# A change to a kernel

A Trainium2 kernel in raw Bass. Each change is traced through the code before it is run; then its result is given, and at the end why.

## The inputs

From the reference program:

~~~python
D_MODEL = 1024
BATCH = 1
SEQ = 512
DEPTH = 2
DEC_BATCH = 8
DEC_SEQ = 4
PAST_LEN = 4096
PAGE_SIZE = 128
MIX_WIDTH = D_MODEL
HEAD_DIM = 64
A_HEADS = 4
A_WIDTH = A_HEADS * HEAD_DIM
A_CHUNK = 128
B_GROUPS = 4
B_WIDTH = MIX_WIDTH // 4
CONV_W = 3
C_HEADS = 8
C_WIDTH = C_HEADS * HEAD_DIM
RET_CHUNK = 128
ROPE_BASE = 10000.0
D_FF = -(-8 * D_MODEL // (3 * 256)) * 256
IN_COLS = 2 * A_WIDTH + 3 * B_WIDTH + 4 * C_WIDTH
EPS = 1e-6
kernel_name = 'hybrid_gmlp_shortconv_retention_step'
_drawn_inputs = setup_inputs
def setup_inputs(seed: int = 0) -> dict:
    key = jax.random.key(seed)
    ks = jax.random.split(key, 24)
    nrm = jax.random.normal
    f32 = jnp.float32
    return {
        'x_prompt': nrm(ks[0], (BATCH, SEQ, D_MODEL), f32),
        'x_sample': nrm(ks[1], (DEC_BATCH, DEC_SEQ, D_MODEL), f32),
        'state_ret': nrm(ks[2], (DEPTH, DEC_BATCH, C_HEADS, HEAD_DIM, HEAD_DIM), f32),
        'state_conv': nrm(ks[3], (DEPTH, DEC_BATCH, CONV_W - 1, B_WIDTH), f32),
        'w_in': nrm(ks[4], (DEPTH, D_MODEL, IN_COLS), f32) * D_MODEL ** -0.5,
        'w_out': nrm(ks[5], (DEPTH, MIX_WIDTH, D_MODEL), f32) * MIX_WIDTH ** -0.5,
        'w_s': nrm(ks[6], (DEPTH, A_HEADS, A_CHUNK, A_CHUNK), f32) * A_CHUNK ** -0.5,
        'b_s': 1.0 + 0.1 * nrm(ks[7], (DEPTH, A_HEADS, A_CHUNK), f32),
        'ln_g': 1.0 + 0.05 * nrm(ks[8], (DEPTH, A_WIDTH), f32),
        'ln_b': 0.02 * nrm(ks[9], (DEPTH, A_WIDTH), f32),
        'conv_w': nrm(ks[10], (DEPTH, CONV_W, B_WIDTH), f32) * CONV_W ** -0.5,
        'g_pre_mix': 1.0 + 0.05 * nrm(ks[11], (DEPTH, D_MODEL), f32),
        'g_post_mix': 1.0 + 0.05 * nrm(ks[12], (DEPTH, D_MODEL), f32),
        'g_pre_ffn': 1.0 + 0.05 * nrm(ks[13], (DEPTH, D_MODEL), f32),
        'g_post_ffn': 1.0 + 0.05 * nrm(ks[14], (DEPTH, D_MODEL), f32),
        'w_gate': nrm(ks[15], (DEPTH, D_MODEL, D_FF), f32) * D_MODEL ** -0.5,
        'w_up': nrm(ks[16], (DEPTH, D_MODEL, D_FF), f32) * D_MODEL ** -0.5,
        'w_down': nrm(ks[17], (DEPTH, D_FF, D_MODEL), f32) * D_FF ** -0.5,
    }
def setup_inputs(seed=0):
    import zlib
    import numpy as np
    out = dict(_drawn_inputs(seed))
    spreads = {}
    factors = {'ln_b': 2.877}
    for name, (base, spread) in spreads.items():
        noise = np.random.default_rng([zlib.crc32(name.encode()), seed]).standard_normal(out[name].shape)
        drawn = base * np.exp(spread * noise) if base else spread * noise
        out[name] = __import__('jax').numpy.asarray(drawn.astype(out[name].dtype))
    for name, factor in factors.items():
        out[name] = (out[name] * factor).astype(out[name].dtype)
    return out
~~~

## The kernel

This version passes the check below. Parts that the changes do not touch are left out, as marked.

~~~python
from contextlib import ExitStack
import numpy as np
import concourse.bass as bass
from concourse import mybir
F32 = mybir.dt.float32
F32R = mybir.dt.float32r
ACT = mybir.ActivationFunctionType
ALU = mybir.AluOpType
P = 128
DEPTH, D, FF = 2, 1024, 2816
SEQ, DB, DS = 512, 8, 4
NS = DB * DS
T = SEQ + NS
H2 = T // 2
CH = 128
NC = SEQ // CH
PARTS = [(0, CH), (CH, CH), (2 * CH, H2 - 2 * CH), (H2, 3 * CH - H2), (3 * CH, CH), (SEQ, NS)]
PART_BANKS = [(0, 1), (2, 3), (4, 5), (2, 3), (6, 7), (5, 5)]
EARLY, SAMPLES = 3, 5
HEADS, HD, AHEADS = 8, 64, 4
# ... lines 21 to 32 left out
        for pair, ks in enumerate(3 * [[4, 4, 4, 4, 4, 2]] + [[2, 2, 2, 2, 4, 4, 4, 2]])
# ... lines 34 to 56 left out
SUM_ORDER = [1, 2, 3, 4]
LEAD = 2
TASKS_AFTER = {
    4: ["setup_weights"], 5: ["setup_rows"], 6: ["turn_k0", "turn_k1"], 7: ["turn_k2", "turn_k3"],
    8: ["turn_v0", "turn_v1"], 9: ["turn_v2"], 10: ["turn_v3"], 13: ["scores0"], 14: ["turn_av"],
    15: ["turn_av_s"], 16: ["chunk0"], 17: ["mix_tokens", "norm_o0"], 18: ["chunk1"],
    19: ["mix_tokens_s", "norm_o1"], 20: ["chunk2"], 21: ["norm_o2"], 22: ["chunk3"],
    23: ["attend_s", "norm_o3"], 24: ["norm_o4", "state_s0"], 25: ["state_s1"],
}
Y_ORDER = [[(0, 0), (0, 1), (1, 0), (1, 1), (2, 0), (3, 0), (2, 1), (3, 1)],
           [(0, 0), (0, 1), (1, 0), (1, 1), (2, 0), (2, 1), (3, 0), (3, 1)]]
def y_count(norm, pair, half):
    return 8 * norm + Y_ORDER[norm].index((pair, half)) + 1
def u2_count(m):
    return 5 * m if m else 1
def c21_count(m):
    return 5 * m + 6 if m + 1 < GROUPS else 5 * m + 5
def add_count(norm, pair, half):
# ... lines 75 to 80 stand in the diff
BY_SCALAR, BY_VECTOR = [0, 1, 2, 3, 4, 5, 6, 8], [7, 9]
OUT_LAST = {2: 0, 3: 1}
G_PRE_MIX, G_POST_MIX, G_PRE_FFN, G_POST_FFN, CONV = 0, 8, 16, 24, 32
NPRM = 38
C_ID, C_BLK, C_CDEC, C_CDECS, C_KDEC, C_KDECS, C_BMASK, C_REP = 0, 128, 256, 260, 264, 272, 280, 288
N_CONST = 320
T_DM, T_DMS, T_COS, T_SIN, T_QD, T_QDS, T_TRIL, T_TRILS = 0, 1024, 1280, 1824, 2368, 2880, 2912, 3040
N_TAB = 3072
def tables():
    f = np.float32
    log_g = np.log(1.0 - 2.0 ** (-5.0 - np.arange(HEADS)))
    scale = HD ** -0.5
    c = np.zeros((P, N_CONST), f)
    c[:, C_ID:C_ID + P] = np.eye(P)
    c[:, C_BLK:C_BLK + P] = np.kron(np.eye(2), np.full((HD, HD), 1.0 / HD))
    part_head = np.arange(P) // HD
    for hp in range(HP):
        c[:, C_CDEC + hp] = np.exp(log_g[2 * hp + part_head] * CH)
# ... lines 99 to 108 left out
    order = sorted(range(HEADS), key=by_parity)
    t[:, T_DM:T_DM + 1024] = dm[order].transpose(1, 0, 2).reshape(P, -1)
# ... lines 111 to 113 left out
    t[:NS, T_DMS:T_DMS + 256] = dms[order].transpose(1, 0, 2).reshape(NS, -1)
    half = HD // 2
# ... lines 116 to 133 left out
        self.sem, self.per, self.n = sem, per_layer, 0
    def at(self, layer, n):
        return layer * self.per + n
# ... lines 137 to 142 left out
def build(nc, x_prompt, x_sample, state_ret, state_conv, w_in, w_out, w_s, b_s, ln_g, ln_b, conv_w,
          g_pre_mix, g_post_mix, g_pre_ffn, g_post_ffn, w_gate, w_up, w_down, const, table,
          y_prompt, y_sample, ret_prompt, ret_sample, conv_prompt, conv_sample, chunkv_sample):
    ctx = ExitStack()
    with ctx:
        at = [(nc.sbuf_base + 31) // 32 * 32]
        def sb(name, shape, dt=F32, where=None):
            size = 4 * int(np.prod(shape[1:]))
            if where is None:
                where = at[0]
                at[0] += (size + 31) // 32 * 32
            buf = nc.alloc_sbuf_tensor_at(name, shape, dt, offset=where)
            place[name] = where
            return buf
        place = {}
        cst = sb("cst", [P, N_CONST])
        x = sb("x", [P, KT, T])
        prm_all = sb("prm_all", [P, DEPTH * NPRM])
# ... lines 161 to 171 stand in the diff
        mix0 = at[0]
        block_size, half_size, tile_size = 4 * 4 * 128, 4 * 4 * H2, 4 * T
        ring0 = (nc.sbuf_usable_end - 16 * block_size) // 32 * 32
        f0 = (ring0 - FT * tile_size) // 32 * 32
        t_at = [mix0 + 2 * half_size * i for i in range(3)] + [place["h_hi"] + 2 * half_size * i for i in range(4)]
        pre0 = mix0 + 6 * half_size
        extra0 = mix0 + FT * tile_size
        group0 = [pre0, ring0]
        assert pre0 + 16 * block_size <= f0 and extra0 + 4 * block_size <= f0
        slot_size, mixed0 = 4 * block_size, extra0 + 4 * block_size
        raw_at = ([ring0 + 2 * block_size * s for s in range(RING)] + [pre0 + A21_AT * block_size, extra0]
                  + [mixed0 + 2 * block_size * i for i in range(3)]
                  + [mixed0, mixed0 + slot_size, extra0 - slot_size])
        hi_at = ([ring0 + 2 * block_size * (RING + s) for s in range(RING)] + [pre0, extra0 + 2 * block_size]
                 + [mix0 + 2 * block_size * i for i in range(3)]
                 + [at_ + 2 * block_size for at_ in raw_at[RING + 5:]])
        raw_at.append(f0 + 4 * tile_size)
        hi_at.append(raw_at[-1] + block_size)
# ... lines 190 to 200 left out
        t_val = [sb(f"t_val{i}", [P, 4, H2], F32, t_at[i]) for i in range(7)]
        t_lo = [sb(f"t_lo{i}", [P, 4, H2], F32R, t_at[i]) for i in range(7)]
        t_hi = [sb(f"t_hi{i}", [P, 4, H2], F32R, t_at[i] + half_size) for i in range(7)]
        b12 = sb("b12", [P, 4, H2], F32, t_at[A22T4] + half_size)
# ... lines 205 to 208 left out
        kept = [sb(f"kept{i}", [P, H2], F32, place["evac1"] + H2 * 4 * i) for i in range(2)]
        u2 = [sb(f"u2_{i}", [P, H2], F32, where) for i, where in enumerate((place["evac1"] + H2 * 8, place["r_post"]))]
        u4 = sb("u4", [P, H2], F32, place["evac1"] + H2 * 12)
        qo = sb("qo", [P, HP, T])
        c_lo = sb("c_lo", [P, HP, T], F32R, place["qo"])
        sg = sb("sg", [P, HP, T])
        c_hi = sb("c_hi", [P, HP, T], F32R, place["sg"])
        a_u = sb("a_u", [P, 2, T])
        a_lo = sb("a_lo", [P, 2, T], F32R, place["a_u"])
        b_b = sb("b_b", [P, 2, T])
        b_lo = sb("b_lo", [P, 2, T], F32R, place["b_b"])
# ... lines 220 to 224 left out
        qd = sb("qd", [P, HP, CH], F32, place["r_post"])
        rn = sb("rn", [P, 2, HP, CH], F32, place["acc"])
        qds = sb("qds", [P, HP, 2, DB, DS])
        probs = sb("probs", [P, 2, HEADS, CH])
        ws_in = sb("ws_in", [P, AHEADS, CH], F32, place["probs"])
        vexp = sb("vexp", [NS, 4, DB, HD], F32, place["probs"])
        z_p = sb("z_p", [P, 2, SEQ + 2], F32, place["sg"])
        z_s = sb("z_s", [P, 2, DB, DS + 2], F32, place["sg"] + 4 * 2 * (SEQ + 2) + 16)
        z_last = sb("z_last", [P, 2, 2 + 2 * DB])
        vn = sb("vn", [P, NC + 1, AW])
        sc_in = sb("sc_in", [2 * DB, BW], F32, place["vn"] + 2560)
# ... lines 236 to 238 left out
        z_rows = sb("z_rows", [2 + 2 * DB, BW], F32, place["ws_t"])
# ... lines 240 to 242 left out
        probs_s = sb("probs_s", [NS, HEADS, NS], F32, place["ln"])
# ... lines 244 to 247 left out
        at[0] = mix0 + 6 * block_size
        xrow = sb("xrow", [P, len(PARTS), D])
        ident = cst[:, C_ID:C_ID + P]
        ps = ctx.enter_context(nc.psum_tensor("ps", [P, 8, 512], F32))
        def sem(name):
            return ctx.enter_context(nc.semaphore(name))
        def signal(name, per=0):
            return Signal(sem(name), per)
        w_landed = [sem(f"w_landed{s}") for s in range(SLOTS)]
        w_hi_made = [sem(f"w_hi_made{s}") for s in range(SLOTS)]
        w_lo_made = [sem(f"w_lo_made{s}") for s in range(SLOTS)]
        w_used = [sem(f"w_used{s}") for s in range(SLOTS)]
        x_landed = [sem(f"x_landed{c}") for c in range(len(PARTS))]
        const_landed, prm_landed = sem("const_landed"), sem("prm_landed")
        eps_set = sem("eps_set")
        waits_carried = sem("waits_carried")
        turned_in, first_tiles_in, last_tiles_in = sem("turned_in"), sem("first_tiles_in"), sem("last_tiles_in")
        prm_turned = sem("prm_turned")
        final_turned, final_out, final_out_vec = sem("final_turned"), sem("final_out"), sem("final_out_vec")
        mix_free = sem("mix_free")
        tables_landed = signal("tables_landed", 16 * 16)
        z_zeroed = signal("z_zeroed", 1)
        stored = signal("stored", 16 * 12)
        h_hi_made = signal("h_hi_made", 2 * 16)
        h_lo_made = signal("h_lo_made", 2 * 16)
# ... lines 273 to 278 stand in the diff
        post_acc = signal("post_acc", 2 * 8)
        y_made = signal("y_made", 2 * 16)
        post_sum = signal("post_sum", 2 * 2)
        post_root = signal("post_root", 2 * 2)
        r_post_made = signal("r_post_made", 2 * 2)
        x_updated = signal("x_updated", 2 * 8)
        win_done, win_out = signal("win_done", N_WIN // 2), signal("win_out", N_WIN)
        wide_done = signal("wide_done", 8)
        gate_done, gate_out = signal("gate_done", PLAIN), signal("gate_out", 2 * PLAIN)
        up_done, up_out = signal("up_done", PLAIN), signal("up_out", 2 * PLAIN)
        silu_made, f_made = signal("silu_made", 2 * PLAIN), signal("f_made", 22)
        f_hi_made, f_lo_made = signal("f_hi_made", 11), signal("f_lo_made", 11)
        scaled_x, t_made = signal("scaled_x", 16), signal("t_made", 8)
        t_hi_made, t_lo_made = signal("t_hi_made", 7), signal("t_lo_made", 7)
        blocks_landed = [signal(f"blocks_landed{b}", 16 * 3 * GROUPS // 2) for b in range(2)]
        a12_landed = [signal(f"a12_landed{b}", 16 * GROUPS // 2) for b in range(2)]
        s_made, s_hi_made, s_lo_made = signal("s_made", 4 * GROUPS), signal("s_hi_made", 7 * GROUPS), signal("s_lo_made", 7 * GROUPS)
        product_done = [signal(f"product_done{b}", 7 * GROUPS // 2) for b in range(2)]
# ... lines 297 to 318 left out
        def cols(half):
            return slice(H2 * half, H2 * half + H2)
        def bank_pair(group, half):
            return ps[:, 4 * group + 2 * half:4 * group + 2 * half + 2, 0:H2]
        def load_part(eng, n):
            t0, m = PARTS[n]
            src = x_prompt[0, t0:t0 + m, :] if n != SAMPLES else x_sample.rearrange("b t d -> (b t) d")
            eng.dma_start(xrow[0:m, n, :], src).then_inc(x_landed[n], 16)
        def rows_out(eng, n, copy, done):
            c, kq = OUTPUTS[n]
            eng.wait_ge(final_turned, n + 1)
            copy(xrow[0:rows_of(c), c, 512 * kq:512 * kq + 512], ps[0:rows_of(c), output_bank(n), :])\
               .then_inc(done, 1)
        def output_bank(n):
            return [0, 1, 4, 5, 2, 3, 6, 7][n % 8]
        def turned_x(n, kq, copy):
            t0, m = PARTS[n]
            return copy(x[:, 4 * kq:4 * kq + 4, t0:t0 + m],
# ... lines 337 to 342 stand in the diff
            e, h = [((1, 0), (0, 0), (1, 1)), ((0, 1), (1, 0), (0, 0))][half][pair - 1]
            return E[e][:, :, cols(h)]
        def alone(eng):
            eng.sem_inc(waits_carried, 1)
        def product(eng, layer, m, i):
            done = product_done[m % 2]
            eng.wait_ge(done.sem, done.at(layer, 7 * (m // 2) + i + 1))
        def place_free(eng, layer, m, i, slot):
            if m >= 2:
                product(eng, layer, m - 2, i)
            elif m == 1:
                eng.wait_ge(w_used[slot], USES[slot] * layer + PLAIN_USES[slot] + 1)
        def banks_of(m):
            return 4 * (m % 2), 4 * (m % 2) + 1, 4 * (m % 2) + 2
        def pair_done(eng, layer, half, done, n, pos):
            if half == 0:
                eng.wait_ge(done.sem, done.at(layer, n))
            else:
# ... lines 361 to 363 left out
        def gain_of(layer, gain, k):
            at_ = DEPTH * gain + KT * layer + k
            return prm_all[:, at_:at_ + 1]
        def tap_of(layer, n):
            at_ = DEPTH * CONV + (NPRM - CONV) * layer + n
            return prm_all[:, at_:at_ + 1]
        @block.sync
        def _(sp):
# ... lines 372 to 381 left out
            for l in range(DEPTH):
# ... lines 383 to 426 left out
                for n, (c, k0, nk) in enumerate(DOWN):
# ... lines 428 to 431 left out
                    elif n == 5:
                        product(sp, l, GROUPS - 2, A22T4)
                    elif n == 1:
                        sp.wait_ge(s_lo_made.sem, s_lo_made.at(l, 7 * GROUPS))
                        product(sp, l, GROUPS - 1, S2T2)
                    elif NTH[DOWN0 + n] == PLAIN_USES[s]:
# ... lines 438 to 442 left out
                if l + 1 < DEPTH:
                    for u in (3, 0, 1, 2):
                        win_in(l + 1, u)
            for n, (c, kq) in enumerate(OUTPUTS):
                order, done = (BY_SCALAR, final_out) if n in BY_SCALAR else (BY_VECTOR, final_out_vec)
                sp.wait_ge(done, order.index(n) + 1)
# ... lines 449 to 453 left out
        def _(pool):
            pool.memset(ones[:], 1.0).then_inc(eps_set, 1)
            pool.memset(eps[:], EPS).then_inc(eps_set, 1)
            for l in range(DEPTH):
# ... lines 458 to 498 left out
        def _(pe):
# ... lines 500 to 502 left out
            def unit_half(layer, pos, ks, source, group, half, first, last, done=None,
# ... lines 504 to 508 left out
                for i, k in enumerate(ks):
# ... lines 510 to 516 left out
                    for ct in range(2):
                        out = ps[:, 4 * group + 2 * half + ct, 0:H2]
                        wh, wl = (w[s][:, i, P * ct:P * ct + P] for w in (w_hi, w_lo))
                        pe.matmul(out, wh, hi[:, cols(half)], start=begins, stop=False)
                        pe.matmul(out, wl, hi[:, cols(half)], start=False, stop=False)
                        mm = pe.matmul(out, wh, lo[:, cols(half)], start=False, stop=ends)
                if half:
                    mm.then_inc(w_used[s], 1)
                elif done is not None:
                    mm.then_inc(done.sem, 1)
            def unit(layer, pos, ks, source, group, first, last, done=None, before_half=lambda half: None):
                for half in range(2):
                    before_half(half)
                    unit_half(layer, pos, ks, source, group, half, first, last, done)
            def from_h(k):
                return h_hi[:, k, :], h_lo[:, k, :]
            def from_g(k):
                return g_hi[:, k, :], g_lo[:, k, :]
            def from_mix(k):
                if k < 2:
                    return ab_hi[:, k, :], a_lo[:, k, :]
                if k < 4:
                    return ab_hi[:, k, :], b_lo[:, k - 2, :]
                return c_hi[:, k - 4, :], c_lo[:, k - 4, :]
            def from_f(k):
# ... lines 542 to 548 stand in the diff
                m = PARTS[n][1]
                for k in range(KT):
                    at_ = m * (k if n == SAMPLES else k % 4)
                    tr = transpose(ps[:, PART_BANKS[n][k // 4], at_:at_ + m],
                                   xrow[0:m, n, P * k:P * k + P], ident[0:m, 0:m])
                tr.then_inc(turned_in, 1)
            def late_parts():
                pe.wait_ge(first_tiles_in, EARLY)
                pe.wait_ge(last_tiles_in, EARLY)
                for n in range(EARLY, len(PARTS)):
                    turn_part(n)
            def normed_units(layer, norm, pos, dones, out, sum_last=lambda: None, behind_first=lambda: None):
                for half in range(2):
                    for i in range(4):
                        def h_ready(k):
                            n = 16 * norm + 8 * half + k + 1
                            pe.wait_ge(h_hi_made.sem, h_hi_made.at(layer, n))
                            pe.wait_ge(h_lo_made.sem, h_lo_made.at(layer, n))
                        if (layer, norm, half, i) == (0, 0, 0, 2):
                            pe.wait_ge(last_tiles_in, len(PARTS))
                        if half and i == 2:
                            pe.wait_ge(pre_root.sem, pre_root.at(layer, 2 * norm + 1))
                        kh = i % 2
                        unit_half(layer, pos + i, range(4 * kh, 4 * kh + 4), from_g if norm else from_h, i // 2, half, kh == 0, kh == 1,
                                  dones[i // 2] if kh else None, h_ready if i < 2 else (lambda k: None))
                        if half == 0 and i == 0:
                            behind_first()
                            sum_last()
                        if (half, i) == ((0, 2) if norm else (1, 0)):
                            sum_squares(layer, pre_acc, 8 * norm + 4, pre_sum, 6, 0)
                pe.wait_ge(*out)
                sum_squares(layer, pre_acc, 8 * norm + 8, pre_sum, 4, 1)
            def post_sums(layer, norm, half):
                sum_squares(layer, post_acc, add_count(norm, 4, half), post_sum, 3 * half, half)
            def idle_products(n):
# ... lines 584 to 597 stand in the diff
                    ins.then_inc(mix_pe.sem, 1)
                    task[0] += 1
                def after(signal, n):
                    pe.wait_ge(signal.sem, signal.at(l, n))
                def setup_weights():
                    pe.wait_ge(tables_landed.sem, tables_landed.at(l, 16 * 16))
                    pe.wait_ge(win_out.sem, win_out.at(l, 4))
                    for h in range(AHEADS):
                        tr = transpose(ps[:, 4, P * h:P * h + P], ws_in[:, h, :], ident)
                    task_done(tr)
                def setup_rows():
                    after(spatial_made, 1)
                    for hp in range(2):
                        transpose(ps[:, 7, 256 + 2 * DB * hp:256 + 2 * DB * (hp + 1)],
                                  sc_in[:, P * hp:P * hp + P], ident[0:2 * DB, 0:2 * DB])
                    first = ws_t[0:DS, :, 0:DS].rearrange("p h (o t) -> p h o t", o=1)
                    task_done(pe.matmul(ps[0:NS, 6, 0:AHEADS * NS].rearrange("p (h b t) -> p h b t", h=AHEADS, t=DS),
                                        cst[0:DS, C_REP:C_REP + NS], over(first, [DS, AHEADS, DB, DS]),
                                        start=True, stop=True))
                def turn(src, bank, dst_c, rows_bank, free):
                    free()
                    for c in range(NC):
                        transpose(ps[:, bank, P * c:P * c + P], src[:, P * c:P * c + P], ident)
# ... lines 621 to 749 left out
                def chunk_step(c):
                    def run():
# ... lines 752 to 754 left out
                        elif c == 1:
                            after(mixed_read, 1)
                        elif c == 2:
# ... lines 758 to 775 left out
                for u in range(N_WIN):
# ... lines 777 to 785 left out
                    elif u >= 4:
# ... lines 787 to 828 left out
                def multiply(m, i):
# ... lines 830 to 838 left out
                    elif i == A11B11:
# ... lines 840 to 843 left out
                    elif i == S2T2:
                        after(c_sums, 5 * (m - 2) + 4)
                    elif i == S3T3:
# ... lines 847 to 849 left out
                    elif i == S1T1:
                        after(c_sums, u2_count(m))
                    elif i == S4B22:
                        after(c_sums, 5 * m + 2)
                    elif i == A22T4:
                        after(c_sums, 5 * m + 3)
                    bank = {A11B11: xb, A12B21: xb, S2T2: yb, S1T1: yb, S4B22: yb, S3T3: vb, A22T4: vb}[i]
                    out = ps[:, bank, 0:H2]
# ... lines 858 to 897 left out
                if l == DEPTH - 1:
                    post_sums(l, 1, 1)
            for n, (c, kq) in enumerate(OUTPUTS):
                if n in (0, 4, 7):
                    pe.wait_ge(x_updated.sem, x_updated.at(DEPTH - 1, {0: 12, 4: 14, 7: 16}[n]))
# ... lines 903 to 909 left out
        def _(act):
            load_part(act, 0)
            for i, g in enumerate((g_pre_mix, g_post_mix, g_pre_ffn, g_post_ffn)):
                act.dma_start(prow[8 * DEPTH * i:8 * DEPTH * (i + 1), :],
                              g.rearrange("l (t p) -> (l t) p", p=P)).then_inc(prm_landed, 16)
            act.dma_start(prow[DEPTH * CONV:, :],
# ... lines 916 to 926 left out
            for l in range(DEPTH):
                def after(signal, n):
                    act.wait_ge(signal.sem, signal.at(l, n))
                def pre_half(ly, norm, half, updated, pairs=range(4), splits=()):
                    gain = G_PRE_FFN if norm else G_PRE_MIX
                    for pair in pairs:
                        updated(pair)
                        for ct in range(2):
                            k = 2 * pair + ct
                            act.activation((g_hi if norm else h_hi)[:, k, cols(half)], x[:, k, cols(half)], ACT.Copy,
                                           scale=gain_of(ly, gain, k)).then_inc(h_hi_made.sem, 1)
                        if pair in splits:
                            split(ly, pair)
                        if half and pair >= 2:
                            act.wait_ge(pre_acc.sem, pre_acc.at(ly, 8 * norm + pair - 1))
                        act.activation(square_room(half, pair), x[:, 2 * pair:2 * pair + 2, cols(half)],
                                       ACT.Square).then_inc(pre_sq.sem, 1)
                def pass_on(norm, half, pairs):
                    ly = l + norm
                    if ly < DEPTH:
                        pre_half(ly, 1 - norm, half, lambda pair: act.wait_ge(
# ... lines 948 to 950 left out
                def pre_root_half(norm, half):
                    act.wait_ge(pre_sum.sem, pre_sum.at(l, 2 * norm + half + 1))
                    act.activation(r_pre[:, 0, cols(half)], ps[:, 6 - 2 * half, 0:H2], ACT.Sqrt,
                                   bias=eps[:, 0:1], scale=1.0 / D).then_inc(pre_root.sem, 1)
                def post_half(norm, pair, gain, pos, half):
# ... lines 956 to 959 left out
                    if pair >= 2:
                        act.wait_ge(post_acc.sem, post_acc.at(l, add_count(norm, pair - 1, half)))
                    squares = acc if pair == 0 else E[0]
                    act.activation(squares[:, :, cols(half)], bank_pair(group, half), ACT.Square)\
                       .then_inc(post_sq.sem, 1)
                    for ct in range(2):
                        k = 2 * pair + ct
                        act.activation(y[:, k, cols(half)], ps[:, 4 * group + 2 * half + ct, 0:H2], ACT.Copy,
                                       scale=gain_of(l, gain, k)).then_inc(y_made.sem, 1)
                def post_root_half(norm, half):
                    act.wait_ge(post_sum.sem, post_sum.at(l, 2 * norm + half + 1))
                    act.activation(r_post[:, 0, cols(half)], ps[:, 3 * half, 0:H2], ACT.Sqrt,
# ... lines 972 to 984 left out
                def swap(pair, n):
# ... lines 986 to 988 left out
                    for qd_ in range(4):
                        to = 32 * (qd_ ^ 1)
                        ins = act.activation(acc[to:to + 32], E[pair % 2][32 * qd_:32 * qd_ + 32], ACT.Copy)
# ... lines 992 to 1109 left out
                def high_part(m, i):
# ... lines 1111 to 1114 left out
                    elif i == A12B21:
# ... lines 1116 to 1121 left out
                def ffn_pair(j, first):
# ... lines 1123 to 1127 left out
                    elif j + 1 < PLAIN:
                        split(l, FFN0 + 4 * j + 2)
                        split(l, FFN0 + 4 * j + 3)
                    if j == 1:
                        after(gate_done, 1)
                        for half in range(2):
                            for k in range(KT):
                                to = ((t_val[A11B11], t_val[A12B21]), (b12, t_val[S4B22]))[half][k // 4]
                                act.activation(to[:, k % 4, :], x[:, k, cols(half)], ACT.Copy,
                                               scale=gain_of(l, G_PRE_FFN, k)).then_inc(scaled_x.sem, 1)
                    for half in range(2):
                        act.wait_ge(gate_out.sem, gate_out.at(l, j * 2 + half + 1 + 2))
                        act.activation(E[1][:, :, cols(half)], E[0][:, :, cols(half)], ACT.Silu)\
# ... lines 1141 to 1159 left out
                def keep_p1(m):
# ... lines 1161 to 1165 left out
                    act.activation(kept[m % 2][:], ps[:, banks_of(m)[0], 0:H2], ACT.Copy).then_inc(p1_kept.sem, 1)
                silued = E[0][:].rearrange("p c t -> p (c t)")
                def silu_first(m):
                    product(act, l, m, A12B21)
                    after(f_made, 2 * (PLAIN + m // 2))
                    act.activation(silued[:, 0:H2], ps[:, banks_of(m)[0], 0:H2], ACT.Silu).then_inc(silu_c.sem, 1)
                def silu_rest(m):
                    after(c_sums, c21_count(m))
                    act.activation(silued[:, H2:], silued[:, H2:], ACT.Silu).then_inc(silu_c.sem, 1)
# ... lines 1175 to 1207 left out
                for n, (pair, k0, nk) in enumerate(DOWN):
# ... lines 1209 to 1214 left out
                    if l + 1 < DEPTH and n + LEAD == N_DOWN - 1:
# ... lines 1216 to 1222 left out
                    elif k0 + nk == FT:
                        for half in range(2):
                            post_half(1, pair, G_POST_FFN, DOWN0 + n, half)
            act.wait_ge(stored.sem, stored.at(DEPTH, 0))
# ... lines 1227 to 1229 left out
        def _(vec):
            vec.sem_inc(gate_out.sem, 2)
            vec.sem_inc(up_out.sem, 2)
            def split(layer, pos, nk=4):
                s = SLOT[pos]
                vec.wait_ge(w_hi_made[s], USES[s] * layer + NTH[pos] + 1)
                vec.tensor_tensor(w_lo[s][:, 0:nk, :], w_raw[s][:, 0:nk, :], w_hi[s][:, 0:nk, :], ALU.subtract)\
# ... lines 1237 to 1243 left out
            vec.tensor_copy(prm_all[:], ps[:, 7, 0:DEPTH * NPRM]).then_inc(prm_turned, 1)
            def recip_post(layer, n, y_made_by, half):
                vec.wait_ge(post_root.sem, post_root.at(layer, n))
                vec.reciprocal(r_post[:, 0, cols(half)], r_post[:, 0, cols(half)]).then_inc(r_post_made.sem, 1)
                vec.wait_ge(r_post_made.sem, r_post_made.at(layer, n))
                vec.wait_ge(y_made.sem, y_made.at(layer, 2 * y_made_by) + 8)
            def update(layer, half, between=lambda pair: None):
                def pair_of(buf, pair):
                    return buf[:, 2 * pair:2 * pair + 2, cols(half)]
                def scale(pair):
                    yy = pair_of(y, pair)
                    return vec_own.mark(vec.tensor_tensor(yy, yy, over(r_post[:, :, cols(half)], [P, 2, H2]),
                                                          ALU.mult))
                scaled = scale(0)
                for pair in range(4):
                    vec.wait_ge(vec_own.sem, vec_own.at(layer, scaled))
                    vec.tensor_tensor(pair_of(x, pair), pair_of(x, pair), pair_of(y, pair), ALU.add)\
                       .then_inc(x_updated.sem, 1)
                    if pair < 3:
                        scaled = scale(pair + 1)
                    between(pair)
            for l in range(DEPTH):
                vec_own.n = 0
                def after(signal, n):
                    vec.wait_ge(signal.sem, signal.at(l, n))
                def then(ins):
                    after(vec_own, vec_own.mark(ins))
                def low_tiles(ly, norm, half, pair):
                    gain = G_PRE_FFN if norm else G_PRE_MIX
                    for k in (2 * pair, 2 * pair + 1):
                        vec.wait_ge(h_hi_made.sem, h_hi_made.at(ly, 16 * norm + 8 * half + k + 1))
                        hi, lo = (g_hi, g_lo) if norm else (h_hi, h_lo)
# ... lines 1276 to 1284 stand in the diff
                        n = 8 * norm + 4 * half + pair
                        vec.wait_ge(pre_sq.sem, pre_sq.at(ly, 8 * norm + 4 * half + pair + 1))
                        if pair > 1:
# ... lines 1288 to 1294 stand in the diff
                    vec.wait_ge(r_pre_made.sem, r_pre_made.at(l, 2 * norm + half + 1))
                def scaled_out(dst, group, half, out, done, n, pos):
                    pair_done(vec, l, half, done, n, pos)
                    vec.tensor_tensor(dst[:, :, cols(half)], bank_pair(group, half),
                                      over(r_pre[:, :, cols(half)], [P, 2, H2]), ALU.mult).then_inc(out.sem, 1)
                def post_add(norm, pair, half):
                    vec.wait_ge(post_sq.sem, post_sq.at(l, y_count(norm, pair, half)))
                    if pair > 1:
# ... lines 1303 to 1310 stand in the diff
                        post_add(0, 2, 0)
                    post_add(norm, 3, 0)
                    recip_post(l, 2 * norm + 1, y_count(norm, 3, 0), 0)
                    def first_half(pair):
                        if pair == 1 and norm == 0:
                            post_add(0, 2, 1)
                        if pair == 3:
                            post_add(norm, 3, 1)
                        if ly < DEPTH:
                            low_tiles(ly, pre, 0, pair)
                    update(l, 0, first_half)
                    if norm and ly < DEPTH:
                        vec.sem_inc(mix_free, 1)
                    if ly < DEPTH:
                        add_squares(ly, pre, 0)
                    recip_post(l, 2 * norm + 2, y_count(norm, 3, 1), 1)
                    update(l, 1, lambda pair: low_tiles(ly, pre, 1, pair) if ly < DEPTH else None)
                    if ly < DEPTH:
                        add_squares(ly, pre, 1)
# ... lines 1330 to 1348 left out
                def rope(pair, n, dst):
# ... lines 1350 to 1355 left out
                    then(vec.tensor_tensor(acc[:], acc[:], sin, ALU.mult))
                    vec.tensor_tensor(out, out, acc[:], ALU.add).then_inc(roped.sem, 1)
# ... lines 1358 to 1380 left out
                def state_out(c):
# ... lines 1382 to 1387 left out
                    vec.tensor_tensor(st_p[:], st_p[:], upd, ALU.add).then_inc(state_made.sem, 1)
# ... lines 1389 to 1405 left out
                def norm_rows(chunks, src, m, n):
# ... lines 1407 to 1409 left out
                    for c in chunks:
                        ins = vec.tensor_scalar(vn[0:m, c, :], src(c), mv[0:m, c, 0:1], rstd[0:m, c:c + 1],
                                                ALU.subtract, ALU.mult)
# ... lines 1413 to 1416 left out
                    vec.tensor_tensor(vn[0:m, part, :], vn[0:m, part, :], over(ln[0:m, 1:2, :], shape), ALU.add)\
# ... lines 1418 to 1425 left out
                def state_s_out(r, banks):
                    for i, hp in enumerate((2 * r, 2 * r + 1)):
                        ins = vec.scalar_tensor_tensor(
                            st_s[:, hp].rearrange("p b e -> p (b e)"), st_s[:, hp].rearrange("p b e -> p (b e)"),
                            cst[:, C_CDECS + hp:C_CDECS + hp + 1], ps[:, banks[i], 0:512], ALU.mult, ALU.add)
# ... lines 1431 to 1433 left out
                for u in range(2, N_WIN):
# ... lines 1435 to 1443 left out
                    elif kh:
# ... lines 1445 to 1499 left out
                    if u == 17:
                        after(mix_pe, TASK["mix_tokens"])
                        mixed = ps[:, 4:6, :].rearrange("p h (c i) -> p h c i", c=NC)
                        for hp in range(2):
                            ins = vec.tensor_tensor(E[1][:, hp, 0:SEQ].rearrange("p (c i) -> p c i", c=NC),
                                                    mixed[:, hp], over(bs[:, hp:hp + 1, :], [P, NC, CH]), ALU.add)
# ... lines 1506 to 1509 left out
                    if u == 19:
                        after(mix_pe, TASK["mix_tokens_s"])
                        for hp in range(2):
                            ins = vec.tensor_tensor(E[0][:, hp, 0:NS].rearrange("p (b t) -> p b t", t=DS),
                                                    ps[:, 4, NS * hp:NS * hp + NS].rearrange("p (b t) -> p b t", t=DS),
                                                    over(bs[:, hp:hp + 1, 0:DS], [P, DB, DS]), ALU.add)
# ... lines 1516 to 1520 left out
                        vec.tensor_tensor(a_lo[:], a_u[:], ab_hi[:, 0:2, :], ALU.subtract)\
                           .then_inc(ab_lo_made.sem, 1)
                    if u == 21:
# ... lines 1524 to 1540 left out
                        for tap in range(3):
                            for ct in range(2):
# ... lines 1543 to 1546 left out
                                for o, z in pairs:
                                    if tap == 0:
                                        ins = vec.tensor_scalar(o, z, w, None, ALU.mult)
                                    else:
                                        ins = vec.scalar_tensor_tensor(o, z, w, o, ALU.mult, ALU.add)
# ... lines 1552 to 1560 left out
                    if u == 23:
# ... lines 1562 to 1566 left out
                        vec.tensor_tensor(b_lo[:], b_b[:], ab_hi[:, 2:4, :], ALU.subtract)\
# ... lines 1568 to 1580 left out
                for i in range(2):
                    after(c_hi_made, i + 1)
                    vec.tensor_tensor(c_lo[:, 2 * i:2 * i + 2, :], qo[:, 2 * i:2 * i + 2, :],
                                      c_hi[:, 2 * i:2 * i + 2, :], ALU.subtract).then_inc(c_lo_made.sem, 1)
# ... lines 1585 to 1594 left out
                def rescale(half, kb):
                    after(scaled_x, 8 * half + 4 * kb + 4)
                    to = ((t_val[A11B11], t_val[A12B21]), (b12, t_val[S4B22]))[half][kb]
                    vec.tensor_tensor(to[:], to[:], over(r_pre[:, :, cols(half)], [P, 4, H2]), ALU.mult)\
                       .then_inc(t_made.sem, 1)
                def combine_tokens(which):
                    for n in which:
# ... lines 1602 to 1605 left out
                        vec.tensor_tensor(to[:], one[:], two[:], ALU.subtract).then_inc(t_made.sem, 1)
                def low_token(i):
                    after(t_hi_made, i + 1)
                    after(t_made, 8)
                    vec.tensor_tensor(t_lo[i][:], t_val[i][:], t_hi[i][:], ALU.subtract).then_inc(t_lo_made.sem, 1)
                def sum_block(m, n):
# ... lines 1612 to 1618 left out
                    one, two, op = {1: (A21_AT, A22_AT, ALU.add), 2: (S1T1, A11B11, ALU.subtract),
                                    3: (A11B11, A21_AT, ALU.subtract), 4: (A12B21, S2T2, ALU.subtract)}[n]
# ... lines 1621 to 1623 left out
                def low_part(m, i):
# ... lines 1625 to 1633 left out
                    vec.tensor_tensor(g_wlo[b][i][:], src[:], g_whi[b][i][:], ALU.subtract).then_inc(s_lo_made.sem, 1)
                def c_of(m, block):
                    return (acc if m % 2 else E[0])[:].rearrange("p c t -> p (c t)")[:, H2 * block:H2 * (block + 1)]
                def sum_u2(m):
# ... lines 1638 to 1641 left out
                    vec.tensor_tensor(u2[m % 2][:], ps[:, banks_of(m)[1], 0:H2], kept[m % 2][:], ALU.add).then_inc(c_sums.sem, 1)
                def sum_u4(m):
# ... lines 1644 to 1646 left out
                    vec.tensor_tensor(u4[:], ps[:, banks_of(m)[1], 0:H2], kept[m % 2][:], ALU.add).then_inc(c_sums.sem, 1)
                def out_c22(m):
# ... lines 1649 to 1651 left out
                    vec.tensor_tensor(c_of(m, 3), ps[:, banks_of(m)[2], 0:H2], u4[:], ALU.add).then_inc(c_sums.sem, 1)
                def out_c12(m):
                    product(vec, l, m, S4B22)
                    vec.tensor_tensor(c_of(m, 1), ps[:, banks_of(m)[1], 0:H2], kept[m % 2][:], ALU.add)\
                       .then_inc(c_sums.sem, 1)
                def out_c21(m):
                    product(vec, l, m, A22T4)
                    after(c_sums, u2_count(m))
                    vec.tensor_tensor(c_of(m, 2), ps[:, banks_of(m)[2], 0:H2], u2[m % 2][:], ALU.add).then_inc(c_sums.sem, 1)
                def gated(m):
# ... lines 1662 to 1665 left out
                    vec.tensor_tensor(tiles[:, 0:H2], ps[:, banks_of(m)[0], 0:H2], silued[:, 0:H2], ALU.mult)\
# ... lines 1667 to 1669 left out
                    ups = acc[:].rearrange("p c t -> p (c t)")
                    vec.tensor_tensor(tiles[:, H2:], ups[:, H2:], silued[:, H2:], ALU.mult).then_inc(f_made.sem, 1)
                def low_f(n):
                    after(f_hi_made, n + 1)
                    vec.tensor_tensor(f_lo[:, 2 * n:2 * n + 2, :], f[:, 2 * n:2 * n + 2, :], f_hi[:, 2 * n:2 * n + 2, :],
                                      ALU.subtract).then_inc(f_lo_made.sem, 1)
                def ffn_pair(j, first):
                    pos = FFN0 + 4 * j
                    if first:
                        recip_pre(1, 0)
                        scaled_out(E[0], 0, 0, gate_out, gate_done, j + 1, pos + 1)
                        scaled_out(acc, 1, 0, up_out, up_done, j + 1, pos + 3)
# ... lines 1682 to 1685 left out
                    elif j + 1 < PLAIN:
# ... lines 1687 to 1711 left out
                    for half in range(2):
                        if not first or half:
                            scaled_out(acc, 1, half, up_out, up_done, j + 1, pos + 3)
                        vec.wait_ge(silu_made.sem, silu_made.at(l, j * 2 + half + 1))
                        vec.wait_ge(up_out.sem, up_out.at(l, j * 2 + half + 1 + 2))
                        vec.tensor_tensor(f[:, 2 * j:2 * j + 2, cols(half)], acc[:, :, cols(half)],
                                          E[1][:, :, cols(half)], ALU.mult).then_inc(f_made.sem, 1)
# ... lines 1719 to 1750 left out
                        low_part(m, A12B21)
                        if m + 1 < GROUPS:
                            sum_block(m + 1, 1)
                        low_part(m, S4B22)
                        if m + 1 < GROUPS:
                            sum_block(m + 1, 2)
                        low_part(m, A22T4)
                        if m + 1 < GROUPS:
                            sum_block(m + 1, 3)
                    else:
                        low_f(1)
                        split(l, DOWN0 + 1)
                        low_f(2)
                    out_c12(n)
                    if m < GROUPS:
                        sum_u2(m)
                out_c21(GROUPS - 1)
                gated(GROUPS - 1)
# ... lines 1769 to 1774 stand in the diff
                        split(l, DOWN0 + n + LEAD, nk=DOWN[n + LEAD][2])
                    if l + 1 < DEPTH and n + LEAD == N_DOWN - 1:
                        for u in (3, 0, 1, 2):
                            split(l + 1, u)
                    if 2 <= n < 5:
                        for i in range(2 * n + 2, min(2 * n + 4, FT // 2)):
                            low_f(i)
                    if k0 + nk == FT:
                        for half in range(2) if pair in (1, 2) else ():
                            post_add(1, pair, half)
                last_pairs(1)
                assert vec_own.n == vec_own.per, vec_own.n
            vec.wait_ge(stored.sem, stored.at(DEPTH, 0))
            for n in BY_VECTOR:
                rows_out(vec, n, vec.tensor_copy, final_out_vec)
_INS = ["x_prompt", "x_sample", "state_ret", "state_conv", "w_in", "w_out", "w_s", "b_s", "ln_g", "ln_b", "conv_w",
        "g_pre_mix", "g_post_mix", "g_pre_ffn", "g_post_ffn", "w_gate", "w_up", "w_down"]
_OUTS = [(1, SEQ, D), (DB, DS, D), (DEPTH, 1, HEADS, HD, HD), (DEPTH, DB, HEADS, HD, HD),
         (DEPTH, 1, 2, BW), (DEPTH, DB, 2, BW), (DEPTH, DB, DS, AHEADS, HD)]
# ... lines 1794 to 1808 left out
~~~

## The check

Each version is built for the chip and then run in the instruction-level simulator with its race detector on. The run must end, and the outputs must be finite and agree with the reference within bounds. A version can fail by a data race, a semaphore race, a deadlock, NaN or inf, wrong values, a read of memory that it has not written, or a refusal by the build. The simulator fills memory that was never written with NaN and refuses most reads of bytes that still belong to an earlier tile.

## Change 1, to the kernel above

~~~diff
--- before.py
+++ after.py
@@ -75,6 +75,8 @@
     adds = [o for pair_half in Y_ORDER[norm] if pair_half[0]
             for o in ((pair_half, (4, pair_half[1])) if pair_half[0] == 3 else (pair_half,))]
     return 8 * norm + adds.index((pair, half)) + 1
+def last_sum(layer, n):
+    return (layer, n) == (DEPTH - 1, add_count(1, 4, 1))
 TASK = {name: n + 1 for n, name in enumerate(t for ts in TASKS_AFTER.values() for t in ts)}
 OUT_ORDER = [(0, 0), (1, 0), (0, 1), (1, 1), (2, 0), (2, 1), (3, 0), (3, 1)]
 OUTPUTS = [(0, 0), (0, 1), (1, 0), (1, 1), (2, 0), (3, 0), (NC, 0), (2, 1), (3, 1), (NC, 1)]
@@ -161,11 +163,14 @@
         prow = sb("prow", [2 * NPRM, P])
         eps = sb("eps", [P, 1])
         spare = sb("spare", [P, 1])
-        ones = sb("ones", [P, P])
+        ones = sb("ones", [P, P], F32R)
         r_pre = sb("r_pre", [P, 1, T])
+        ones_last = sb("ones_last", [P, P], F32, place["r_pre"])
         r_post = sb("r_post", [P, 1, T])
         acc = sb("acc", [P, 2, T])
+        sum_lo = sb("sum_lo", [P, T], F32R, place["acc"])
         E = [sb(f"evac{i}", [P, 2, T]) for i in range(2)]
+        sum_hi = [sb(f"sum_hi{i}", [P, T], F32R, place[f"evac{i}"]) for i in range(2)]
         h_hi = sb("h_hi", [P, KT, T], F32R)
         h_lo = sb("h_lo", [P, KT, T], F32R)
         y = sb("y", [P, KT, T], F32, place["h_hi"])
@@ -273,6 +278,9 @@
         pre_sq = signal("pre_sq", 2 * 8)
         pre_acc = signal("pre_acc", 2 * 8)
         pre_sum = signal("pre_sum", 2 * 2)
+        pre_hi, pre_left = signal("pre_hi", 2 * 2), signal("pre_left", 2 * 2)
+        post_hi, post_left = signal("post_hi", 2 * 2), signal("post_left", 2 * 2)
+        ones_last_set = sem("ones_last_set")
         pre_root = signal("pre_root", 2 * 2)
         r_pre_made = signal("r_pre_made", 2 * 2)
         post_sq = signal("post_sq", 2 * 8)
@@ -337,6 +345,8 @@
                         ps[:, PART_BANKS[n][kq], 0:4 * m].rearrange("p (k t) -> p k t", k=4))
         def rows_of(c):
             return P if c < NC else NS
+        def hi_room(post, half):
+            return sum_hi[0][:, cols(half)] if post or half else sum_hi[1][:, cols(1)]
         def square_room(half, pair):
             if pair == 0:
                 return acc[:, :, cols(half)]
@@ -542,7 +552,13 @@
                 return f_hi[:, k, :], f_lo[:, k, :]
             def sum_squares(layer, squares, n, sums, bank, half):
                 pe.wait_ge(squares.sem, squares.at(layer, n))
-                pe.matmul(ps[:, bank, 0:H2], ones[:], acc[:, 0, cols(half)], start=True, stop=True)\
+                if sums is post_sum and last_sum(layer, n):
+                    pe.wait_ge(ones_last_set, 1)
+                    pe.matmul(ps[:, bank, 0:H2], ones_last[:], acc[:, 0, cols(half)], start=True, stop=True)\
+                      .then_inc(sums.sem, 1)
+                    return
+                pe.matmul(ps[:, bank, 0:H2], ones[:], hi_room(sums is post_sum, half), start=True, stop=False)
+                pe.matmul(ps[:, bank, 0:H2], ones[:], sum_lo[:, cols(half)], start=False, stop=True)\
                   .then_inc(sums.sem, 1)
             def turn_part(n):
                 pe.wait_ge(x_landed[n], 16)
@@ -584,14 +600,14 @@
                 for _ in range(n):
                     pe.matmul(ps[:, 6, 0:P], ones[:], ones[:], start=True, stop=True)
             pe.wait_ge(eps_set, 2)
-            idle_products(10)
+            idle_products(40)
             pe.wait_ge(const_landed, 16)
             for n in range(EARLY):
                 turn_part(n)
             pe.wait_ge(prm_landed, 16 * 5)
             transpose(ps[:, 7, 0:DEPTH * NPRM], prow[:],
                       ident[0:DEPTH * NPRM, 0:DEPTH * NPRM]).then_inc(prm_turned, 1)
-            idle_products(12)
+            idle_products(48)
             for l in range(DEPTH):
                 task = [0]
                 def task_done(ins):
@@ -1276,9 +1292,16 @@
                         vec.scalar_tensor_tensor(lo[:, k, cols(half)], x[:, k, cols(half)],
                                                  gain_of(ly, gain, k), hi[:, k, cols(half)],
                                                  ALU.mult, ALU.subtract).then_inc(h_lo_made.sem, 1)
-                def fold(ly, half, added, n):
+                def fold(ly, half, added, n, hi_made, left, order):
+                    room = hi_room(added is post_acc, half)
                     vec.wait_ge(added.sem, added.at(ly, n))
-                    vec.tensor_tensor(acc[:, 0, cols(half)], acc[:, 0, cols(half)], acc[:, 1, cols(half)], ALU.add)\
+                    vec.tensor_tensor(room, acc[:, 0, cols(half)], acc[:, 1, cols(half)], ALU.add)\
+                       .then_inc(hi_made.sem, 1)
+                    vec.wait_ge(hi_made.sem, hi_made.at(ly, order))
+                    vec.tensor_tensor(acc[:, 0, cols(half)], acc[:, 0, cols(half)], room, ALU.subtract)\
+                       .then_inc(left.sem, 1)
+                    vec.wait_ge(left.sem, left.at(ly, order))
+                    vec.tensor_tensor(sum_lo[:, cols(half)], acc[:, 0, cols(half)], acc[:, 1, cols(half)], ALU.add)\
                        .then_inc(added.sem, 1)
                 def add_squares(ly, norm, half):
                     for pair in range(1, 4):
@@ -1288,7 +1311,7 @@
                             vec.wait_ge(pre_acc.sem, pre_acc.at(ly, n - 1))
                         vec.tensor_tensor(acc[:, :, cols(half)], acc[:, :, cols(half)],
                                           square_room(half, pair), ALU.add).then_inc(pre_acc.sem, 1)
-                    fold(ly, half, pre_acc, 8 * norm + 4 * half + 3)
+                    fold(ly, half, pre_acc, 8 * norm + 4 * half + 3, pre_hi, pre_left, 2 * norm + half + 1)
                 def recip_pre(norm, half):
                     vec.wait_ge(pre_root.sem, pre_root.at(l, 2 * norm + half + 1))
                     vec.reciprocal(r_pre[:, 0, cols(half)], r_pre[:, 0, cols(half)]).then_inc(r_pre_made.sem, 1)
@@ -1303,8 +1326,12 @@
                         vec.wait_ge(post_acc.sem, post_acc.at(l, add_count(norm, pair - 1, half)))
                     vec.tensor_tensor(acc[:, :, cols(half)], acc[:, :, cols(half)], E[0][:, :, cols(half)],
                                       ALU.add).then_inc(post_acc.sem, 1)
-                    if pair == 3:
-                        fold(l, half, post_acc, add_count(norm, 3, half))
+                    if pair == 3 and last_sum(l, add_count(norm, 3, half) + 1):
+                        vec.wait_ge(post_acc.sem, post_acc.at(l, add_count(norm, 3, half)))
+                        vec.tensor_tensor(acc[:, 0, cols(half)], acc[:, 0, cols(half)], acc[:, 1, cols(half)],
+                                          ALU.add).then_inc(post_acc.sem, 1)
+                    elif pair == 3:
+                        fold(l, half, post_acc, add_count(norm, 3, half), post_hi, post_left, 2 * norm + half + 1)
                 def last_pairs(norm):
                     ly, pre = l + norm, 1 - norm
                     if norm == 0:
@@ -1769,6 +1796,8 @@
                 low_f(3)
                 for n, (pair, k0, nk) in enumerate(DOWN):
                     if n == 0:
+                        if l == DEPTH - 1:
+                            vec.memset(ones_last[:], 1.0).then_inc(ones_last_set, 1)
                         low_f(4)
                         low_f(5)
                     if n + LEAD < N_DOWN:
~~~

### Trace

1. The diff, hunk by hunk.
 - `last_sum(layer, n)` is new, a host-side test.
 - `ones` becomes F32R. `ones_last` (F32, 512 bytes) lies on `r_pre`. `sum_lo` lies on `acc`. `sum_hi[0]` and `sum_hi[1]` lie on `evac0` and `evac1`.
 - New semaphores: `pre_hi`, `pre_left`, `post_hi`, `post_left` (4 per layer each) and `ones_last_set`.
 - `hi_room` picks the place of the high part.
 - `sum_squares` becomes two F32R matmuls in one bank, except for the last sum.
 - `idle_products` counts go from 10 and 12 to 40 and 48, in bank 6.
 - `fold` becomes three vector operations. `add_squares` and `post_add` pass the new signals.
 - The vector engine sets `ones_last` at DOWN n = 0 of the last layer.

2. Space and shapes. Every new buffer has an explicit `where`, so `at[0]` does not move. `ones` keeps 512 bytes. `ones_last` takes 512 of `r_pre`'s 2176 bytes. `sum_hi` and `sum_lo` take 2176 bytes each, which is ct 0 of a `[P, 2, T]` buffer. Each `place[...]` used is filled by an earlier line. Five semaphores are added. The total depends on `SLOTS`, which is left out, so it cannot be formed.

3. Does `last_sum` pick the same sum on both engines? For norm 1 `adds` is (1,0),(1,1),(2,0),(2,1),(3,0),(4,0),(3,1),(4,1), so `add_count(1, 4, 1)` = 16 and `add_count(1, 3, 1)` + 1 = 16. Norm 0 stays at 8 or below, and (1, 3, 0) + 1 = 14. PE passes `add_count(norm, 4, half)`, which is 16 only for norm 1, half 1. The two branches pair up, and `sums is post_sum` keeps pre sums out, whose n reaches 16 too: `8 * norm + 8` = 16. That collision is closed by the identity test.

4. Counts of `pre_acc` and `post_acc`. Old `fold` incremented `added` once. New `fold` does so once, on its third operation. Pre: three adds plus one gives 4 per half, and PE waits for 8·norm+4 and 8·norm+8. Post: norm 0 has adds (1,0),(1,1),(2,0),(3,0),(4,0),(2,1),(3,1),(4,1), and `last_pairs` issues (2,0),(3,0)+fold, then (2,1),(3,1)+fold. The last-sum branch also increments once.

5. Counts of the new signals. `order` is 2·norm+half+1, so 1 to 4 per layer with base 4·layer. Calls for the next layer use `ly`, so pre at layer 1, half 0 waits for 5 after four earlier increments. `post_hi` at layer 1 ends at 7 because the last fold is skipped, and nothing waits for 8. The only incrementer and waiter is the vector engine, in order. The initial layer-0 pre call is in left-out lines. It must have made `pre_acc` reach 4 and 8, which it can do only through `add_squares`, whose printed form passes the new arguments.

6. Hazards inside `fold`. The first operation writes `room` from acc0 and acc1. The second waits for `hi_made` and writes acc0 = acc0 − room in place. The third waits for `left` and writes `sum_lo`, the same bytes as acc0, from acc0 and acc1, element by element at equal addresses. Both read-after-write pairs carry a wait, as the Trainium skill on VectorE demands for same-engine reads. Values: hi is the rounded a0+a1, and lo is (a0−hi)+a1, the rest. Hi plus lo carries the sum to more bits than one F32R value.

7. Does the pre half-0 high part overwrite live squares? `hi_room(False, 0)` is E[1] ct 0, columns of half 1. `square_room(0, 3)` is E[1] h1, read by the pair-3 add, whose completion `fold` waits for. Half-1 squares go to E[0] h1, E[1] h0 and E[0] h0, so ACT does not touch E[1] h1 while PE reads it.

8. Pre half 1: the room is E[0] h1. `square_room(1, 1)` was there and its add is done, since each later add waits on `pre_acc`. Pair 3's squares lie in E[0] h0. Disjoint.

9. Who next writes these rooms? In the FFN `scaled_out(E[0], 0, 0, ...)` writes E[0] h0 only, not E[0] h1. The half-1 writes need r_pre of half 1, so `pre_root`, so `pre_sum`, so PE's read is finished. `Silu` into E[1] cols(1) waits for half 1's `gate_out`. In the window phase the filling of E by `scaled_out` likewise follows `recip_pre`. Some of those calls are left out, but the printed `scaled_out` reads `r_pre` for its own half, and the hi of half 0 in E[1] h1 is read by a sum issued before that of half 1. The data that would land in E[1] h1 needs the half-1 root.

10. Post rooms: E[0] cols(half). `post_half` puts squares of pairs 1 to 3 in E[0] cols(half), and `post_add(…, 3, half)` has read them before `fold` writes. After (3,0) ACT still writes squares of half 1, in E[0] h1, disjoint from the h0 room. The next pre half 0 writes E[0] h0 at pair 2, after `x_updated`, which follows `recip_post`, `post_root` and `post_sum` of half 0. Could pre half 0 of the next norm reach E[0] h1 while post half 1's hi is there? Its rooms are E[1] h0, E[0] h0, E[1] h1: no. Its hi goes to E[1] h1 also, not E[0]. Pre half 1, pair 1 writes E[0] h1 after half 1's `x_updated`, so after that `post_sum`.

11. PE sees both parts: it waits for `added`, incremented by the third operation, which itself waited for the first. The order is transitive. The two matmuls write one bank: `start=True, stop=False`, then `start=False, stop=True`. Per the Trainium skill on PSUM the first clears the bits and writes, and the second adds. Only the second increments `sums`, so ACT reads late enough.

12. `ones_last`. It overwrites columns 0 to 127 of `r_pre` at layer 1, DOWN n = 0. Printed readers of `r_pre` are `recip_pre`, `scaled_out` and `rescale`, all vector and earlier in that queue, and the vector engine's own wait on `up_out` in `ffn_pair` shows them complete. ACT's `pre_root_half` write for norm 1 is long consumed. No later pre exists, as `ly < DEPTH` fails at l = 1, norm 1. PE waits `ones_last_set` ≥ 1, and its moving operand `acc[:, 0, ...]` is F32 like `ones_last`, written by the last-sum add it waited for.

13. Operand legality. Both matmul operands are F32R in the new sums and in `idle_products`, and the last sum is F32 with F32. Vector writes to F32R and reads of F32R already exist (`w_lo`, `w_hi`). `pool.memset(ones[:], 1.0)` now writes an F32R tensor, and 1.0 is exact under any rounding. The Trainium skill does not say whether memset takes that dtype, so a refusal remains the residual doubt.

14. Idle products write bank 6 only. Early parts use banks 0 to 5 and the parameters bank 7. Part 4, which uses bank 6, is turned later by the same in-order PE. `eps_set` ≥ 2 still orders the memset before them.

15. Weighing: no count, room or order breaks. The riskiest new access is the half-0 high part in E[1] columns of half 1. It is closed by `square_room`, whose half-1 rooms avoid it, and by `pre_root.at(l, 2 * norm + half + 1)` ahead of later writers. The doubt left is the F32R memset at build. The forecast is a pass.

Verdict before the run: it passes the check (chance of passing: 80 in 100).

### Result

The version was refused by the build.

~~~text
AssertionError: memset: ap has dtype dt.float32r, which MEMSET cannot write (the compiler back end fails NEFF generation with NCC_IXCG864, an ISA check); memset a float32 bitcast of the access pattern instead, ap.bitcast(dt.float32), which fills it with the constant's float32 bits (a float32r matmul truncates the low 12 mantissa bits of whatever the tile holds)
  line 1835, in kernel: build(nc, *args)
  line 463, in build: @block.gpsimd
  line 465, in _: pool.memset(ones[:], 1.0).then_inc(eps_set, 1)
~~~

## Trying a fix

Step 13 named this fault as its residual doubt. The message refuses `pool.memset(ones[:], 1.0)` because the change made `ones` F32R. A repair can fill those bytes through a float32 view, as the message puts it, and keep the F32R operand; the other printed memsets write F32.

~~~diff
--- before.py
+++ after.py
@@ -463,5 +463,5 @@
         @block.gpsimd
         def _(pool):
-            pool.memset(ones[:], 1.0).then_inc(eps_set, 1)
+            pool.memset(ones[:].bitcast(F32), 1.0).then_inc(eps_set, 1)
             pool.memset(eps[:], EPS).then_inc(eps_set, 1)
             for l in range(DEPTH):
~~~

The memset now writes float32 bits of 1.0 into the same 512 bytes per partition. The low 12 mantissa bits of 1.0 are zero, so the truncation named in the message changes nothing. Counts, places and the `eps_set` order stay. The risk left is a second refusal or race hidden by the first, such as in a left-out user of `ones` or of the rooms in `evac0` and `evac1`; the printed lines show none. Chance of passing: 87 in 100.

The patched version passed the check.

The run confirms that the memset through `ones[:].bitcast(F32)` builds and that the split sums pass the check; it was not run on a chip. The patch cures the fault for the check: the fill writes float32, and `ones` stays F32R at the matmuls. It gives up no part of the change, since `ones_last`, the split sums and the idle counts stay. No other printed memset needs mending.

## Why change 1 failed

The rule is that MEMSET cannot write a float32r access pattern, and it comes from the message alone, which calls it an ISA check of the compiler back end. It concerns the dtype of the output, so the constant plays no part in the refusal. Before the change `ones = sb("ones", [P, P])` took the default `F32`, and the same memset line was legal.

On a chip. The build refuses this version, so no program exists and nothing reaches a chip.

The trace in hindsight. Step 13 went wrong. It quoted `pool.memset(ones[:], 1.0)` and saw that it now writes an F32R tensor, but argued that 1.0 is exact under any rounding, which answers a question of value and not of operand legality. It left the dtype as a residual doubt, and step 15 forecast a pass over it.

The precedents it cited, `w_lo` and `w_hi`, do not cover a memset. The same diff fills `ones_last`, a separate `F32` buffer, with `vec.memset(ones_last[:], 1.0)`, and every F32R write otherwise printed is a `tensor_tensor`, `scalar_tensor_tensor` or `activation`. That is a missing precedent, not proof.

Step 9 leaned partly on left-out calls. The patched version keeps its rooms, and its run showed no race there.

To carry over. When a change retypes a buffer to float32r, list every instruction that writes it and check each against that dtype; a memset must write a float32 view, with float32r kept for the matmul operand.
